# A change to a kernel

A Trainium2 kernel in Tile. Each change is traced through the code before it is run; then its result is given, and at the end why.

## The inputs

From the reference program:

~~~python
D_MODEL = 1024
BATCH = 1
SEQ = 512
DEPTH = 2
SSM_GROUP_CH = 16
SSM_GROUPS = D_MODEL // 32
SSM_WIDTH = SSM_GROUPS * SSM_GROUP_CH
SSM_STATE = 64
DT_MIN = 1e-3
DT_MAX = 1e-1
EIG_CLIP = 1e-4
HEAD_DIM = 64
ATTN_HEADS = D_MODEL // 128
ATTN_WIDTH = ATTN_HEADS * HEAD_DIM
Q_BLOCK = 128
N_IN = SSM_WIDTH + 3 * ATTN_WIDTH + ATTN_HEADS + 2 * D_MODEL
D_FF = ((8 * D_MODEL + 3 * 256 - 1) // (3 * 256)) * 256
N_MOD = 6
RMS_EPS = 1e-6
kernel_name = "hybrid_s5_fox_gated_block"
_drawn_inputs = setup_inputs
def setup_inputs(seed: int = 0) -> dict:
    key = jax.random.key(seed)
    ks = jax.random.split(key, 32)
    f32 = jnp.float32
    nrm = lambda k, shape, s: jax.random.normal(k, shape, f32) * s
    L, D, G, P, H = DEPTH, D_MODEL, SSM_GROUPS, SSM_STATE, SSM_GROUP_CH
    lam_im0 = jnp.pi * jnp.arange(P, dtype=f32)
    return {
        "x": nrm(ks[0], (BATCH, SEQ, D), 1.0),
        "c": nrm(ks[1], (BATCH, D), 1.0),
        "w_ada": nrm(ks[2], (L, D, N_MOD * D), 0.5 * D ** -0.5),
        "b_ada": nrm(ks[3], (L, N_MOD * D), 0.02),
        "g_pre_mix": 1.0 + nrm(ks[4], (L, D), 0.02),
        "g_post_mix": 1.0 + nrm(ks[5], (L, D), 0.02),
        "g_pre_ffn": 1.0 + nrm(ks[6], (L, D), 0.02),
        "g_post_ffn": 1.0 + nrm(ks[7], (L, D), 0.02),
        "w_in": nrm(ks[8], (L, D, N_IN), D ** -0.5),
        "lam_re": -0.5 + nrm(ks[9], (L, G, P), 0.01),
        "lam_im": lam_im0 + nrm(ks[10], (L, G, P), 0.01),
        "log_dt": jax.random.uniform(ks[11], (L, G), f32, math.log(DT_MIN), math.log(DT_MAX)),
        "b_re": nrm(ks[12], (L, G, P, H), (2 * H) ** -0.5),
        "b_im": nrm(ks[13], (L, G, P, H), (2 * H) ** -0.5),
        "c_re": nrm(ks[14], (L, G, H, P), (2 * P) ** -0.5),
        "c_im": nrm(ks[15], (L, G, H, P), (2 * P) ** -0.5),
        "d_skip": nrm(ks[16], (L, SSM_WIDTH), 1.0),
        "w_glu": nrm(ks[17], (L, SSM_WIDTH, SSM_WIDTH), SSM_WIDTH ** -0.5),
        "b_glu": nrm(ks[18], (L, SSM_WIDTH), 0.02),
        "b_f": jax.random.uniform(ks[19], (L, ATTN_HEADS), f32, 1.0, 5.0),
        "w_pa": nrm(ks[20], (L, SSM_WIDTH, D), SSM_WIDTH ** -0.5),
        "w_pb": nrm(ks[21], (L, ATTN_WIDTH, D), ATTN_WIDTH ** -0.5),
        "w_o": nrm(ks[22], (L, D, D), D ** -0.5),
        "w_ffn_gate": nrm(ks[23], (L, D, D_FF), D ** -0.5),
        "w_ffn_up": nrm(ks[24], (L, D, D_FF), D ** -0.5),
        "w_ffn_down": nrm(ks[25], (L, D_FF, D), D_FF ** -0.5),
    }
def setup_inputs(seed=0):
    import zlib
    import numpy as np
    out = dict(_drawn_inputs(seed))
    spreads = {}
    factors = {'g_pre_mix': 5.599,
     'g_post_mix': 6.293,
     'g_pre_ffn': 5.119,
     'g_post_ffn': 6.879,
     'lam_re': 64.0,
     'lam_im': 11.197,
     'log_dt': 15.536,
     'b_re': 20.527,
     'b_im': 20.955,
     'c_re': 20.299,
     'c_im': 18.779,
     'b_glu': 8.0}
    for name, (base, spread) in spreads.items():
        noise = np.random.default_rng([zlib.crc32(name.encode()), seed]).standard_normal(out[name].shape)
        drawn = base * np.exp(spread * noise) if base else spread * noise
        out[name] = __import__('jax').numpy.asarray(drawn.astype(out[name].dtype))
    for name, factor in factors.items():
        out[name] = (out[name] * factor).astype(out[name].dtype)
    return out
~~~

## The kernel

This version passes the check below. Parts that the changes do not touch are left out, as marked.

~~~python
import contextlib
import numpy as np
import concourse.bacc as bacc
import concourse.bass as bass
import concourse.tile as tile
from concourse import mybir
from concourse.bass_utils import run_bass_kernel_spmd
from concourse.masks import make_identity
F32 = mybir.dt.float32
F32R = mybir.dt.float32r
BF16 = mybir.dt.bfloat16
I32 = mybir.dt.int32
AF = mybir.ActivationFunctionType
ALU = mybir.AluOpType
PSUM = bass.MemoryType.PSUM
L, S, D, FF = 2, 512, 1024, 2816
KT = D // 128
FT = FF // 128
H = 8
NP = 16
ROUND = 12582912.0
VB_ADA, VG1, VG2, VG3, VG4, VBG, VBF, VD = 0, 48, 56, 64, 72, 80, 84, 85
NV = 89
class Weave:
    def __init__(self, tc):
        self.tc = tc
        self.t = 0.0
        self.side = []
    def add(self, gen, delay=0.0, lift=0):
        self.side.append([self.t + delay, gen, lift])
    def step(self, e):
        try:
            with self.tc.high_priority(offset=e[2]) if e[2] else contextlib.nullcontext():
                e[0] = self.t + next(e[1])
        except StopIteration:
            self.side.remove(e)
    def poll(self):
        for e in list(self.side):
            if e[0] <= self.t:
                self.step(e)
    def wait(self, cond):
        while not cond():
            e = min(self.side, key=lambda e: e[0])
            self.t = max(self.t, e[0])
            self.step(e)
    def run(self, jobs, look=11.0, ring=3):
        i, ahead, held, got = 0, 0.0, 0, []
        for k, (cost, (_, n), prep, body) in enumerate(jobs):
# ... lines 49 to 58 left out
def trunk(tc, a, out, dbg=None):
    nc = tc.nc
    v, g, sc, te = nc.vector, nc.gpsimd, nc.scalar, nc.tensor
    W = Weave(tc)
    def mm(o, lhsT, rhs, **kw):
        te.matmul(o, lhsT, rhs, **kw)
        n = rhs.free_size()
        if any(kw.get("tile_position", (0, 0))):
            W.t += 0.025
        else:
            W.t += n / 2400 * (1 if rhs.dtype != F32 else 2 if kw.get("is_transpose") else 4)
    with contextlib.ExitStack() as ctx:
        ctx.enter_context(tc.manual_schedule(engines={mybir.EngineType.PE}))
        cp = ctx.enter_context(tc.tile_pool(name="cp", bufs=1))
        wp = ctx.enter_context(tc.tile_pool(name="wp", bufs=2))
        bp = ctx.enter_context(tc.tile_pool(name="bp", bufs=1))
        qp = ctx.enter_context(tc.tile_pool(name="qp", bufs=11))
        tp = ctx.enter_context(tc.tile_pool(name="tp", bufs=4))
        sp = ctx.enter_context(tc.tile_pool(name="sp", bufs=4))
        pg = ctx.enter_context(tc.tile_pool(name="pg", bufs=4, space=PSUM))
        ps = ctx.enter_context(tc.tile_pool(name="ps", bufs=2, space=PSUM))
        def slot(i, dt=F32, name="b", shape=(128, 4, 512)):
            return bp.tile(list(shape), dt, tag=f"slot{i}", name=name)
        def quad(shape=(128, 2, 512), dt=F32, name="p"):
            return qp.tile(list(shape), dt, tag="quad", name=name)
        def tmp(shape=(128, 512), dt=F32, name="t"):
            return tp.tile(list(shape), dt, tag="tmp", name=name)
        def ch(name="c"):
            return tp.tile([128, 2, 256], F32, tag="ch", name=name, bufs=4)
        def half(name="f"):
            return tp.tile([128, 256], F32, tag="half", name=name, bufs=3)
        def gps(name="gp"):
            return pg.tile([128, 512], F32, tag="g", name=name)
        def mps(name="mp"):
            return ps.tile([128, 512], F32, tag="m", name=name)
        def aps(name="ap"):
            return ps.tile([128, 512], F32, tag="s", name=name)
        xT = cp.tile([128, KT, S], F32, name="xT")
        vec = cp.tile([128, L, NV], F32, name="vec")
        lam = cp.tile([128, 3, L * NP], F32, name="lam")
        cc = cp.tile([128, KT], F32, name="cc")
# ... lines 100 to 104 left out
        ident = cp.tile([128, 128], F32, name="ident")
        make_identity(nc, ident)
        ones = cp.tile([128, 32], F32, name="ones")
        g.memset(ones, 1.0)
        eye4 = cp.tile([128, 128], F32, name="eye4")
# ... lines 110 to 112 left out
        cond = cp.tile([128, KT], F32, name="cond")
        sc.activation(cond, cc, AF.Silu)
        mod = cp.tile([128, L, 48], F32, name="mod")
        modg = cp.tile([128, L, 4, 8], F32, name="modg")
        hbg = cp.tile([128, L, 4], F32, name="hbg")
        v.tensor_scalar(hbg, vec[:, :, VBG:VBG + 4], 0.5, None, ALU.mult)
        have = set()
        def derive(l, m, c0, c1):
            sl = mod[:, l, 8 * m + c0:8 * m + c1]
            def gv(at):
                return vec[:, l, at + c0:at + c1]
            if m == 1:
# ... lines 125 to 151 left out
        def ada_later(ns, pace):
            for n in ns:
                l, m = divmod(n, 6)
                for hf in range(2):
                    acc = sp.tile([128, 512], F32, tag="acc", name="acc", bufs=1)
                    for q in range(4):
                        w = wp.tile([128, 1024], F32, tag="wraw", name="aw", bufs=3)
                        nc.sync.dma_start(w, a["w_ada"][n - 2, hf, q])
                        for i in range(2):
                            kt = 2 * q + i
                            wk = w[:, 512 * i:512 * i + 512]
                            if kt == 0:
                                v.tensor_scalar(acc, wk, cond[:, 0:1], None, ALU.mult)
                            else:
                                v.scalar_tensor_tensor(acc, wk, cond[:, kt:kt + 1], acc, ALU.mult, ALU.add)
                        yield pace if q < 3 else pace + 2.0
                    p = aps("adap")
                    av = acc.rearrange("p (m j i) -> p m j i", m=4, j=4)
                    for j in range(4):
                        mm(p[32 * j:32 * j + 32, 0:128], ones, av[:, :, j, :], start=True, stop=True,
                           tile_position=(0, 32 * j))
                    tr = tmp([128, 128], name="adat")
                    v.transpose(tr, p[:, 0:128])
                    c0, c1 = 4 * hf, 4 * hf + 4
                    v.tensor_tensor(mod[:, l, 8 * m + c0:8 * m + c1],
                                    tr.rearrange("p (m r) -> p m r", r=32)[:, :, 0],
                                    vec[:, l, 8 * m + c0:8 * m + c1], ALU.add)
                    derive(l, m, c0, c1)
        def unit(src, n=1024, at=None, lo_eng=None, pin=False):
            raw = wp.tile([128, 1024], F32, tag="wraw", name="wraw", bufs=3)
            nc.sync.dma_start(raw[:, 0:n], src)
            if at is None:
                w = wp.tile([128, 2, 1024], F32R, tag="wpair", name="wpair", bufs=3)
# ... lines 185 to 192 left out
        def at_quads():
            return quad([128, 1024], F32R, "khi"), quad([128, 1024], F32R, "klo")
        def at_slot(i):
            t = slot(i, F32R, "kept", (128, 2, 1024))
            return t[:, 0], t[:, 1]
        ALL = slice(0, 512)
        HALF = (slice(0, 256), slice(256, 512))
        def gemm(p, w, xs, kts, off=0, first=True, last=True, cs=ALL):
            hi, lo = w
            n = len(kts)
            for i, kt in enumerate(kts):
                c = off + 128 * i
                xh, xl = (x[:, cs] for x in xs(kt))
                mm(p[:, cs], hi[:, c:c + 128], xh, start=(first and i == 0), stop=False)
                mm(p[:, cs], hi[:, c:c + 128], xl, start=False, stop=False)
                mm(p[:, cs], lo[:, c:c + 128], xh, start=False, stop=(last and i == n - 1))
                if cs is ALL or i % 2:
                    W.poll()
        def split_x(hi, lo, src):
            sc.copy(hi, src)
            v.tensor_tensor(lo, src, hi.bitcast(F32), ALU.subtract)
        def kpair(ts):
            return lambda kt: (ts[0][kt // 4][:, kt % 4], ts[1][kt // 4][:, kt % 4])
        H_PRIO = [300, 200, 100, 0]
        X_ENG = "vvgg"
        def rms_sums(sqs, n):
# ... lines 219 to 225 left out
            m, y, t1, t2 = (sp.tile([128, nt], F32, tag=x, name=x, bufs=2) for x in ("nm", "ny", "nt", "nu"))
            yi = sp.tile([128, nt], I32, tag="nyi", name="nyi", bufs=2)
# ... lines 228 to 240 left out
        def rms_rows(yf, n):
            y, f = yf
            q = mps("rbp")
            for t in range(n // 128):
                mm(q[:, 128 * t:128 * t + 128], y[:, t:t + 1].to_broadcast([128, 128]), ident,
                   is_transpose=True, start=True, stop=True)
            return q, f
        def rms_bcast(rows, n):
            rb = half("rb") if n == 256 else tmp(name="rb")
            sc.mul(rb, rows[0][:, 0:n], rows[1])
            return rb
        def add_sq(acc, src, k, e=None):
            n = src.shape[-1]
            if k == 0:
                sc.activation(acc, src, AF.Square)
            else:
                t = half("sqt") if n == 256 else tmp(name="sqt")
                sc.activation(t, src, AF.Square)
                (e or g).tensor_tensor(acc, acc, t, ALU.add)
        def new_h(r):
            t = [slot(i, F32R, "h") for i in r]
            return [t[0], t[2]], [t[1], t[3]]
# ... lines 263 to 288 left out
            def __init__(self, r):
                self.r, self.hs, self.made = r, None, [0, 0]
            def ready(self, hf, j=4):
                W.wait(lambda: self.made[hf] >= j)
# ... lines 293 to 338 left out
        def y_tile(l, which, ys, acc, p, m, k, cs):
            gi = 1 if which == 0 else 3
            if which:
                o = ys[m // 4][:, m % 4, cs]
                v.tensor_tensor(o, p[:, cs], o, ALU.add)
                add_sq(acc[:, cs], o, k, v if cs is not ALL else None)
                sc.activation(o, o, AF.Copy, scale=modg[:, l, gi, m:m + 1])
                return
            sc.activation(ys[m // 4][:, m % 4, cs], p[:, cs], AF.Copy, scale=modg[:, l, gi, m:m + 1])
            add_sq(acc[:, cs], p[:, cs], k, v if k > 5 else None)
        def small(name):
            return cp.tile([128, L * NP], F32, name=name)
        bank = []
        def sm():
            t, n = bank
            bank[1] = n + 1
            return t[n % 64 // 32][:, n % 32]
        def TT(x, y, op):
            o = sm()
            v.tensor_tensor(o, x, y, op)
            return o
        def TS(x, s1, op0, s2=None, op1=None):
            o = sm()
            if op1 is None:
                v.tensor_scalar(o, x, s1, None, op0)
            else:
                v.tensor_scalar(o, x, s1, s2, op0, op1)
            return o
        def STT(x, s, y, op0, op1):
            o = sm()
            v.scalar_tensor_tensor(o, x, s, y, op0, op1)
            return o
        def rnd(x, scale):
            k = TS(x, scale, ALU.mult)
            k = TS(k, ROUND, ALU.add)
            return TS(k, ROUND, ALU.subtract)
# ... lines 375 to 388 left out
        def cmul(xr, xi, yr, yi):
            re = TT(TT(xr, yr, ALU.mult), TT(xi, yi, ALU.mult), ALU.subtract)
            im = TT(TT(xr, yi, ALU.mult), TT(xi, yr, ALU.mult), ALU.add)
            return re, im
        def unitize(xr, xi):
            n = TT(TT(xr, xr, ALU.mult), TT(xi, xi, ALU.mult), ALU.add)
            f = TS(n, -0.5, ALU.mult, 1.5, ALU.add)
            return TT(xr, f, ALU.mult), TT(xi, f, ALU.mult)
        rho4 = small("rho4")
        f0 = [small("f0r"), small("f0i")]
        lpw = [cp.tile([128, L * NP, 3], F32, name=f"lpw{i}") for i in range(2)]
        lpn = [cp.tile([128, L * NP, 3], F32, name=f"lpn{i}") for i in range(2)]
        lpd = [cp.tile([128, L * NP, 4], F32, name=f"lpd{i}") for i in range(2)]
        head = cp.tile([128, 2, L * NP, 8], F32, name="head")
        phs = [[small(f"ph{k}{i}") for i in range(2)] for k in range(4)]
        def ssm_small():
            bank[:] = [[quad([128, 32, L * NP], name="bank") for _ in range(2)], 0]
            held = quad([128, 32, L * NP], name="held")
            lre = held[:, 0]
            v.tensor_scalar(lre, lam[:, 0], -1e-4, None, ALU.min)
# ... lines 409 to 428 left out
            v.tensor_copy(e, expf(ar))
            yield
            p = TS(z, 1.0 / 362880, ALU.mult)
            for c in (-1.0 / 5040, 1.0 / 120, -1.0 / 6):
# ... lines 433 to 441 left out
            v.tensor_copy(c1[1], ci)
            yield
            lp = [[lpd[i][:, :, 3 - k] for i in range(2)] for k in range(4)]
            for i in range(2):
# ... lines 446 to 450 left out
            for k in range(3):
                for i in range(2):
                    v.tensor_copy(lpw[i][:, :, k], lp[k][i])
                    v.tensor_scalar(lpn[i][:, :, k], lp[k][i], -1.0, None, ALU.mult)
            yield
            n = TT(TT(lre, lre, ALU.mult), TT(lam[:, 1], lam[:, 1], ALU.mult), ALU.add)
            inv = sm()
# ... lines 458 to 464 left out
            e2 = TT(e, e, ALU.mult)
            v.tensor_tensor(rho4, e2, e2, ALU.mult)
            cr, ci = unitize(*cmul(c1[0], c1[1], c1[0], c1[1]))
            v.memset(head[:, 0, :, 0], 1.0)
            v.memset(head[:, 1, :, 0], 0.0)
            for k in range(7):
                cr, ci = unitize(*cmul(cr, ci, cr, ci))
                if k < 3:
                    rotate(v, head, [cr, ci], 1 << k, L * NP)
                else:
                    v.tensor_copy(phs[k - 3][0], cr)
                    v.tensor_copy(phs[k - 3][1], ci)
        def rotate(e, tab, ph, n, npr):
            sh = [128, 2, npr, n]
            pb = [x.unsqueeze(1).unsqueeze(3).to_broadcast(sh) for x in ph]
            xy = quad([128, 2, 2, npr, n], name="rt")
            x, y = xy[:, 0], xy[:, 1]
            src = tab[:, :, :, 0:n]
            e.tensor_tensor(x, src, pb[0], ALU.mult)
            e.tensor_tensor(y, src, pb[1], ALU.mult)
            e.tensor_tensor(tab[:, 0, :, n:2 * n], x[:, 0], y[:, 1], ALU.subtract)
            e.tensor_tensor(tab[:, 1, :, n:2 * n], x[:, 1], y[:, 0], ALU.add)
        def ssm_quarter(l, q, st):
            ps4 = slice(NP * l + 4 * q, NP * l + 4 * q + 4)
            C = quad([128, 1024], name="C")
            bc = C[:, 0:256].rearrange("p (k a b) -> p k a b", k=4, a=4)
            b0 = C[:, 256:512].rearrange("p (k a g b) -> p k a g b", k=2, a=4, g=2)
            cxy = C[:, 512:768].rearrange("p (i k a b) -> p i k a b", i=2, k=2, a=4)
            cf = C[:, 768:896].rearrange("p (k a b) -> p k a b", k=2, a=4)
            nc.sync.dma_start(bc, a["bc"][:, l, q])
            def halves(tile, k0, k1):
                for h in range(2):
                    yield slice(64 * h, 64 * h + 64), tile[64 * h:64 * h + 64, :, k0:k1, h, :]
            def pmul(e, w, pw, pn, n, re, im, k0):
                sh = [128, 4, n, 16]
                wb = [w[:, i].unsqueeze(2).to_broadcast(sh) for i in range(2)]
                pb = [x[:, ps4].unsqueeze(3).to_broadcast(sh) for x in pw]
                qb = [x[:, ps4].unsqueeze(3).to_broadcast(sh) for x in pn]
                xy = quad([128, 4, 4, n, 16], name="pm")
                e.tensor_tensor(xy[:, 0], wb[0], pb[0], ALU.mult)
                e.tensor_tensor(xy[:, 1], wb[1], pb[1], ALU.mult)
                e.tensor_tensor(xy[:, 2], wb[0], qb[1], ALU.mult)
                e.tensor_tensor(xy[:, 3], wb[1], qb[0], ALU.mult)
                for pr, o in halves(re, k0, k0 + n):
                    e.tensor_tensor(o, xy[pr, 0], xy[pr, 1], ALU.subtract)
                for pr, o in halves(im, k0, k0 + n):
                    e.tensor_tensor(o, xy[pr, 2], xy[pr, 3], ALU.add)
            B = quad([128, 2, 4, 4, 2, 16], name="B")
            g.memset(B, 0.0)
            pmul(g, bc[:, 0:2], lpd, lpd, 4, B[:, 0], B[:, 1], 0)
            v.memset(b0, 0.0)
            for h in range(2):
                pr = slice(64 * h, 64 * h + 64)
                v.tensor_copy(b0[pr, :, :, h, :], bc[pr, 0:2])
            f = [f0[i][:, ps4].unsqueeze(1).unsqueeze(3).to_broadcast([128, 2, 4, 16]) for i in range(2)]
            v.tensor_tensor(cxy[:, 0], bc[:, 2:4], f[0], ALU.mult)
            v.tensor_tensor(cxy[:, 1], bc[:, 2:4], f[1], ALU.mult)
            v.tensor_tensor(cf[:, 0], cxy[:, 0, 0], cxy[:, 1, 1], ALU.subtract)
            v.tensor_tensor(cf[:, 1], cxy[:, 0, 1], cxy[:, 1, 0], ALU.add)
            G = quad([128, 2, 4, 4, 2, 16], name="G")
            g.memset(G, 0.0)
            pmul(v, cf, lpw, lpn, 3, G[:, 0], G[:, 1], 1)
            for h in range(2):
                pr = slice(64 * h, 64 * h + 64)
                v.tensor_copy(G[pr, 0, :, 0, h, :], cf[pr, 0])
                v.tensor_scalar(G[pr, 1, :, 0, h, :], cf[pr, 1], -1.0, None, ALU.mult)
            T = quad([128, 2, 4, 128], name="T")
            g.tensor_copy(T[:, :, :, 0:8], head[:, :, ps4])
            for k in range(4):
                rotate(g, T, [phs[k][i][:, ps4] for i in range(2)], 8 << k, 4)
            yield WAIT["b"][l]
            blt = quad([128, 2, 4, 128], name="blt")
            for i in range(2):
                p = mps("bltp")
                for j in range(4):
                    mm(p[:, 128 * j:128 * j + 128], B[:, i, j].rearrange("p a b c -> p (a b c)"),
                       ident, is_transpose=True, start=True, stop=True)
                sc.copy(blt[:, i].rearrange("p a b -> p (a b)"), p)
            yield WAIT["g"][l]
            M = quad([128, 2, 4, 128], name="M")
            g.memset(M[:, 0], 0.0)
            p = mps("mtp")
            for im in range(2):
                for j in range(4):
                    mm(p[32 * j:32 * j + 32, 0:128], b0[:, im, j].rearrange("p b c -> p (b c)"),
                       G[:, im, j].rearrange("p a b c -> p (a b c)"), start=(im == 0), stop=(im == 1),
                       tile_position=(0, 32 * j))
            row = C[:, 896:1024]
            v.scalar_tensor_tensor(row, eye4, vec[:, l, VD + q:VD + q + 1], p[:, 0:128], ALU.mult, ALU.add)
            for r in range(4):
                for j in range(4):
                    sc.copy(M[32 * r:32 * r + 32, 0, j, 32 * r:128], row[32 * j:32 * j + 32, 0:128 - 32 * r])
            while "U" not in st:
                yield 0.5
            U = st["U"]
            S_ = []
            for i in range(2):
                p = aps("sp")
                for j in range(4):
                    mm(p[:, 128 * j:128 * j + 128], blt[:, i, j], U[:, 4 * q + j], start=True, stop=True)
                S_.append(p)
            tq = [T[:, i].rearrange("p a b -> p (a b)") for i in range(2)]
            w, x = quad(name="w"), quad(name="rx")
            v.tensor_tensor(w[:, 0], S_[0], tq[0], ALU.mult)
            v.tensor_tensor(x[:, 1], S_[0], tq[1], ALU.mult)
            v.tensor_tensor(x[:, 0], S_[1], tq[1], ALU.mult)
            v.tensor_tensor(w[:, 1], S_[1], tq[0], ALU.mult)
            v.tensor_tensor(w[:, 0], w[:, 0], x[:, 0], ALU.add)
            v.tensor_tensor(w[:, 1], w[:, 1], x[:, 1], ALU.subtract)
            for i in range(2):
                for j in range(4):
                    pr = NP * l + 4 * q + j
                    o = w[:, i, 128 * j:128 * j + 128]
                    v.tensor_tensor_scan(o, rho4[:, pr:pr + 1].to_broadcast([128, 128]), o, 0.0,
                                         ALU.mult, ALU.add)
            X, x = quad([128, 2, 4, 128], name="X"), quad([128, 2, 4, 128], name="rx")
            g.memset(X[:, :, :, 0:1], 0.0)
            sv = [w[:, i].rearrange("p (a b) -> p a b", a=4)[:, :, 0:127] for i in range(2)]
            tv = [T[:, i, :, 0:127] for i in range(2)]
            Xs, xs = [X[:, i, :, 1:128] for i in range(2)], [x[:, i, :, 0:127] for i in range(2)]
            v.tensor_tensor(Xs[0], sv[0], tv[0], ALU.mult)
            v.tensor_tensor(xs[0], sv[1], tv[1], ALU.mult)
            v.tensor_tensor(Xs[0], Xs[0], xs[0], ALU.subtract)
            v.tensor_tensor(Xs[1], sv[0], tv[1], ALU.mult)
            v.tensor_tensor(xs[1], sv[1], tv[0], ALU.mult)
            v.tensor_tensor(Xs[1], Xs[1], xs[1], ALU.add)
            if q < 3:
                W.add(ssm_quarter(l, q + 1, st))
            yield WAIT["x"][l]
            p = mps("yp")
            for j in range(4):
                o = p[:, 128 * j:128 * j + 128]
                mm(o, U[:, 4 * q + j], M[:, 0, j], start=True, stop=False)
                for i in range(2):
                    mm(o, X[:, i, j], G[:, i, j].rearrange("p a b c -> p (a b c)"), start=False, stop=(i == 1))
            zn = M[:, 1].rearrange("p j (a b) -> p j a b", a=4)
            sc.activation(zn.rearrange("p j a b -> p a j b"),
                          p.rearrange("p (a j b) -> p a j b", a=4, j=4), AF.Gelu_apprx_tanh)
            yield WAIT["z"][l]
            p = mps("ztp")
            for j in range(4):
                mm(p[:, 128 * j:128 * j + 128], M[:, 1, j], ident, is_transpose=True, start=True, stop=True)
            z = st["z"]
            sc.copy(z[:, q].rearrange("p (c j) -> p j c", j=4), p.rearrange("p (j c) -> p j c", j=4))
            st["nz"] = q + 1
            if (l, q) == (0, 3):
                W.add(ada_later([2, 3, 4], 4.0))
        def u_chunks(st, un, u_slot):
            U = slot(u_slot, name="U", shape=(128, NP, 128))
            for q in range(4):
                p = mps("utp")
                for j in range(4):
                    mm(p[:, 128 * j:128 * j + 128], un[:, 4 * q + j].rearrange("p a b -> p (a b)"),
                       ident, is_transpose=True, start=True, stop=True)
                sc.copy(U[:, 4 * q:4 * q + 4].rearrange("p a b -> p (a b)"), p)
                if q < 3:
                    yield 1.2
            yield 1.5
            st["U"] = U
        jobs = []
        def job(cost, n, prep, body):
            jobs.append((cost, (n, n) if isinstance(n, int) else n, prep, body))
        def tok_part(p, w, hx, q, lhs_cols, ks=(0, 1)):
            for kk in ks:
                kt = 2 * q + kk
                wh, wl = (x[:, 512 * kk:512 * kk + 512] for x in w)
                for t in range(4):
                    xh, xl = (lhs_cols(x, t) for x in hx(kt))
                    mm(p[t], xh, wh, start=(kt == 0), stop=False)
                    mm(p[t], xh, wl, start=False, stop=False)
                    mm(p[t], xl, wh, start=False, stop=(kt == KT - 1))
                    if t % 2:
                        W.poll()
        def tok_jobs(src, st, lhs_cols, evac):
            box = []
            def body(q, w):
                if q == 0:
                    box.extend(gps("tokp") for _ in range(4))
                tok_part(box, w, st["hx"], q, lhs_cols)
                if q == 3:
                    evac(box)
            for q in range(4):
                job(5.2, 1, lambda q=q: unit(src[q]), lambda w, q=q: body(q, w))
        def chunk_cols(x, j):
            return x.rearrange("p (c j) -> p j c", j=4)[:, j]
        def u_done(st, R, p):
            un = slot(R[7], name="un", shape=(128, NP, 4, 32))
            for j in range(4):
                sc.copy(un[:, :, j], p[j].rearrange("p (a b) -> p a b", b=32))
            W.add(u_chunks(st, un, R[8]), 1.0)
        def qk_evac(st, m, p, cs):
            if m < 4:
                sc.activation(st["q"][:, m, cs], p[:, cs], AF.Copy, scale=-0.125)
            else:
                sc.copy(st["k"][:, m - 4, cs], p[:, cs])
        def qk_src(l, m):
            return a["w_q"][l, m] if m < 4 else a["w_k"][l, m - 4]
        def start_ssm(l, R, st):
            st["z"] = slot(R[9], name="z")
            st["nz"] = 0
            W.add(ssm_quarter(l, 0, st), SSMD if l == 0 else 0.0)
        def forget(l, st, fw):
            p = gps("fp")
            for kt in range(KT):
                xh, xl = st["hx"](kt)
                mm(p, fw[:, kt], xh, start=(kt == 0), stop=False)
                mm(p, fw[:, kt], xl, start=False, stop=(kt == KT - 1))
            fa, fb, fc = (tmp([8, 512], name=n) for n in ("fa", "fb", "fc"))
            sc.activation(fb, p[32:40, :], AF.Identity, bias=vec[32:40, l, VBF:VBF + 1])
            v.tensor_tensor(fa, p[0:8, :], fb, ALU.add)
# ... lines 675 to 678 left out
            v.tensor_tensor(fa, fa, fb, ALU.subtract)
            v.tensor_tensor_scan(fc, ones[0:8, 0:1].to_broadcast([8, 512]), fa, 0.0, ALU.mult, ALU.add)
            st["cum"] = tc.dram_tile([8, 512], F32, name=f"cumd{l}")
            nc.sync.dma_start(st["cum"], fc)
        def f_weights(l):
            fraw = sp.tile([128, KT, 8], F32, tag="fraw", name="fraw", bufs=1)
            nc.sync.dma_start(fraw, a["w_f"][l])
            fw = wp.tile([128, KT, 128], F32R, tag="wraw", name="fw", bufs=3)
            g.memset(fw.bitcast(F32), 0.0)
            sc.copy(fw[:, :, 0:8], fraw)
            v.tensor_tensor(fw[:, :, 32:40], fraw, fw[:, :, 0:8].bitcast(F32), ALU.subtract)
            return fw
        def attention(l, st):
# ... lines 692 to 694 left out
            def decay(hp):
                cb = cbs[hp] = [tmp(name="cb") for _ in range(2)]
                for e in range(2):
                    nc.sync.dma_start(cb[e], st["cum"][2 * hp + e:2 * hp + e + 1, :].to_broadcast([128, 512]))
# ... lines 699 to 712 left out
            def scores(hp, i):
# ... lines 714 to 728 left out
                for e in range(2):
                    s = ss[e]
                    mn, rs, rr = (sp.tile([128, 1], F32, tag=t, name=t) for t in ("mn", "rs", "rr"))
# ... lines 732 to 737 left out
            def turn(i, sx):
                n = 128 * (i + 1)
                pt = quad(name="pt")
                for e in range(2):
                    tps = mps("tps")
                    for j in range(i + 1):
                        mm(tps[:, 128 * j:128 * j + 128], sx[:, e, 128 * j:128 * j + 128], ident,
                           is_transpose=True, start=True, stop=True)
                    sc.copy(pt[:, e, 0:n], tps[:, 0:n])
                return pt
            def output(hp, i, pt):
                if i == 3:
                    ah.append(quad(dt=F32R, name="ah"))
                o = gps("ops")
                for j in range(i + 1):
                    for e in range(2):
                        h = 2 * hp + e
                        mm(o[64 * e:64 * e + 64, 0:128], vs[:, j, 64 * h:64 * h + 64],
                           pt[:, e, 128 * j:128 * j + 128], start=(j == 0), stop=(j == i),
                           tile_position=(0, 64 * e))
                cs = slice(128 * i, 128 * i + 128)
                split_x(ah[hp][:, 0, cs], ah[hp][:, 1, cs], o[:, 0:128])
# ... lines 760 to 794 left out
        def mix_jobs(l, R, st, done, nxt):
            def f_job(at):
                if at == FP[l]:
                    job(3.5, 0, lambda: f_weights(l), lambda fw: forget(l, st, fw))
            for m in range(done, 8):
                def body(w, m=m):
                    p = gps("qkp")
                    gemm(p, w, st["hx"], range(KT))
                    qk_evac(st, m, p, ALL)
                job(5.2, 1, lambda m=m: unit(qk_src(l, m)), body)
                f_job(m)
            def v_evac(p):
                st["v"] = slot(R[6], name="v")
                for t in range(4):
                    sc.copy(st["v"][:, t], p[t])
# ... lines 810 to 812 left out
            def ga_body(w, m):
                if m == 0:
                    t = slot(R[7], name="ma")
                    ma.extend(t[:, i] for i in range(4))
                if m >= 4:
                    ma.append(tp.tile([128, 512], F32, tag="ch", name="ma", bufs=4))
                p = gps("gap")
                gemm(p, w, st["hx"], range(KT))
                sc.activation(ma[m], p, AF.Tanh, scale=0.5)
# ... lines 822 to 849 left out
            def pa_body(w, m0):
                for i in range(2):
                    p = gps("pap")
                    gemm(p, w, lambda kt: (yh[kt], yl[kt]), range(4), off=512 * i)
                    o = ma[m0 + i]
                    v.scalar_tensor_tensor(o, o, 1.0, p, ALU.add, ALU.mult)
                if m0 == 6:
                    st["pa"] = True
            sgs = []
            def gb_body(w, m):
                if m % 4 == 0:
                    t = slot(R[8 + m // 4], name="sg")
                    sgs.extend(t[:, i] for i in range(4))
                p = gps("gbp")
                gemm(p, w, st["hx"], range(KT))
                sc.activation(sgs[m], p, AF.Tanh, scale=0.5)
# ... lines 866 to 889 left out
            def wo_end(p, hf, m, k, end):
                y_tile(l, 0, o_st["y"], o_st["acc"], p, m, k, HALF[hf])
                if end:
                    W.add(finish(l, 0, o_st["y"], o_st["acc"], hf, nxt), WAIT["y"][0])
            def wo_four(ws):
                W.wait(lambda: (l, 2) in have)
                o_st["y"] = [slot(R[4 + i], name="y") for i in range(2)]
                o_st["acc"] = tmp(name="sq")
                p = [gps("wop") for _ in range(4)]
                for k0, k1 in ((0, 6), (6, 8)):
                    for m in range(4):
                        o_st[m] = ws[m]
                        gemm(p[m], [x[:, 128 * k0:] for x in ws[m]], kpair(ms), range(k0, k1),
                             first=(k0 == 0), last=(k1 == KT), cs=HALF[0])
                for m in range(4):
                    wo_end(p[m], 0, m, m, False)
            def wo_body(w, hf, m, k, end):
                if hf == 0:
                    o_st[m] = w
                p = gps("wop")
                gemm(p, o_st[m], kpair(ms), range(KT), cs=HALF[hf])
                wo_end(p, hf, m, k, end)
            def wo_unit(m):
                return unit(a["w_o"][l, m], at=at_slot(R[{0: 6, 2: 8, 5: 7, 6: 9}[m]]) if m in (0, 2, 5, 6) else at_quads(),
                            lo_eng=eng[LO_O[m]])
            job(10.4, 0, lambda: [wo_unit(m) for m in range(4)], wo_four)
            for m in range(4, 8):
                job(2.6, 0, lambda m=m: wo_unit(m), lambda w, m=m: wo_body(w, 0, m, m, m == 7))
            for k, m in enumerate((1, 0, 5, 3, 2, 6, 4, 7)):
                job(2.6, 0, None, lambda _, k=k, m=m: wo_body(None, 1, m, k, k == 7))
        def ffn_jobs(l, R, prev, nxt):
            act = {}
            def hx(kt):
                return kpair(prev.hs)(kt)
            def new_act(f):
                if f == 4 or f >= 16:
                    act[f] = quad(dt=F32R, name="act")
                    return
                n = f if f < 4 else f - 1 if f < 8 else f - 8
                if n % 2 == 0:
                    t = slot(R[n // 2], F32R, "act", (128, 2, 2, 512))
                    act[f], act[f + 1] = t[:, 0], t[:, 1]
            def silu(pa, cs):
                t = tmp([128, cs.stop - cs.start], name="sil")
                sc.activation(t, pa[:, cs], AF.Silu)
                return t
            def joined(f, t, pb, cs):
                t2 = tmp([128, cs.stop - cs.start], name="actf")
                v.tensor_tensor(t2, t, pb[:, cs], ALU.mult)
                split_x(act[f][:, 0, cs], act[f][:, 1, cs], t2)
            kept = {}
            def pair_first(ws, hf):
                cs = HALF[hf]
                if hf == 0:
                    kept[0], kept[1] = ws[0:2], ws[2:4]
                    for f in range(4):
                        new_act(f)
                p = [[gps("gtp"), gps("upp")] for f in range(2)]
                for j in range(4):
                    prev.ready(hf, j + 1)
                    for f in range(2):
                        for i in range(2):
                            kts = range(2 * j, 2 * j + 2)
                            gemm(p[f][i], [x[:, 256 * j:] for x in kept[f][i]], hx, kts, first=(j == 0),
                                 last=(j == 3), cs=cs)
                    W.poll()
                for f in range(2):
                    joined(f, silu(p[f][0], cs), p[f][1], cs)
            def one(f, ws, cs):
                pa = gps("gtp")
                gemm(pa, ws[0], hx, range(KT), cs=cs)
                t = silu(pa, cs)
                pb = gps("upp")
                gemm(pb, ws[1], hx, range(KT), cs=cs)
                joined(f, t, pb, cs)
            def kept_one(f, ws, hf):
                if hf == 0:
                    kept[f] = ws
                    if f == 4:
                        new_act(f)
                one(f, kept[f], HALF[hf])
            def gu(f, at):
                return [unit(a[w][l, f], at=at[i]() if at[i] else None, lo_eng=eng[LO_F[f][i]])
                        for i, w in enumerate(("w_gate", "w_up"))]
            def in_r(i):
                return lambda: at_slot(R[i])
            job(10.4, (1, 0), lambda: gu(0, [at_quads, at_quads]) + gu(1, [at_quads, None]), lambda ws: pair_first(ws, 0))
            job(5.2, (2, 0), lambda: gu(4, [None, None]), lambda ws: kept_one(4, ws, 0))
            job(5.2, 0, lambda: gu(2, [at_quads, at_quads]), lambda ws: kept_one(2, ws, 0))
            job(5.2, 0, lambda: gu(3, [in_r(2), in_r(3)]), lambda ws: kept_one(3, ws, 0))
            job(10.4, (0, 1), None, lambda _: pair_first(None, 1))
            job(5.2, (0, 2), None, lambda _: kept_one(4, None, 1))
            job(5.2, 0, None, lambda _: kept_one(2, None, 1))
            job(5.2, 0, None, lambda _: kept_one(3, None, 1))
            box = {}
            def gate(w, f):
                p = gps("gtp")
                gemm(p, w, hx, range(KT))
                box[f] = silu(p, ALL)
                if f == 6 and l == 0:
                    W.add(ada_later(range(5, 12), 3.6))
            def up(w, f):
                new_act(f)
                p = gps("upp")
                gemm(p, w, hx, range(KT))
                joined(f, box.pop(f), p, ALL)
            d_st = {}
            def ax(kt):
                return act[kt][:, 0], act[kt][:, 1]
            def d_unit(m, k0, k1, at=None):
                return unit(a["w_down"][l, m, :, 128 * k0:128 * k1], 128 * (k1 - k0), at=at)
            def down_first(w, m):
                if m == 0:
                    d_st["y"] = [slot(R[4 + j], name="y") for j in range(2)]
                p = gps("dnp")
                gemm(p, w, ax, range(8))
                sc.copy(d_st["y"][m // 4][:, m % 4], p)
            for f in range(5, FT):
                job(5.2, 1, lambda f=f: unit(a["w_gate"][l, f]), lambda w, f=f: gate(w, f))
# ... lines 1009 to 1013 left out
            def down(w, m, i, k, cs):
                if (m, i) == (0, 0):
                    W.wait(lambda: (l, 5) in have)
                    d_st["acc"] = tmp(name="sq")
                if i == 0:
                    box["p"] = gps("dnp")
                k0, k1 = cuts[i]
                gemm(box["p"], w, ax, range(k0, k1), first=(i == 0), last=(i == 1), cs=cs)
                if i == 1:
                    y_tile(l, 1, d_st["y"], d_st["acc"], box["p"], m, k, cs)
# ... lines 1024 to 1027 left out
            def half_down(w, hf, m, i, end):
                if hf == 0:
                    dk[m, i] = w
                down(dk[m, i], m, i, m, HALF[hf])
                if end:
                    W.add(finish(l, 1, d_st["y"], d_st["acc"], hf, nxt), WAIT["y"][1])
            def kept_at(m, i):
                return at_slot(R[2 * m - 2 + i]) if m < 6 else at_quads() if m == 6 else None
            for hf in range(2):
                for m in range(4, KT):
                    for i in range(2):
                        job(2.3, (hf == 0, hf) if m == 7 else 0,
                            None if hf else lambda m=m, i=i: d_unit(m, *cuts[i], at=kept_at(m, i)),
                            lambda w, hf=hf, m=m, i=i: half_down(w, hf, m, i, (m, i) == (7, 1)))
        def first_jobs(l, R, prev, st):
            kept = {}
            def first4(ws, hf):
                cs = HALF[hf]
                if hf == 0:
                    st["q"] = slot(R[4], name="q")
                    for m in range(4):
                        kept[m] = ws[m]
                p = [gps("qkp") for _ in range(4)]
                for j in range(4):
                    prev.ready(hf, j + 1)
                    for m in range(4):
                        gemm(p[m], [x[:, 256 * j:] for x in kept[m]], st["hx"], range(2 * j, 2 * j + 2),
                             first=(j == 0), last=(j == 3), cs=cs)
                for m in range(4):
                    qk_evac(st, m, p[m], cs)
            def body(w, hf, m):
                if (hf, m) == (0, 4):
                    st["k"] = slot(R[5], name="k")
                if hf == 0:
                    kept[m] = w
                p = gps("qkp")
                gemm(p, kept[m], st["hx"], range(KT), cs=HALF[hf])
                qk_evac(st, m, p, HALF[hf])
            def w_unit(m):
                return unit(qk_src(l, m), at=at_slot(R[m]) if m > 5 else None if m == 2 else at_quads(), lo_eng=eng[LO_Q[m]])
            for hf in range(2):
                job(10.4, ((1, 0), (0, 1))[hf], None if hf else lambda: [w_unit(m) for m in range(4)],
# ... lines 1070 to 1073 left out
            tok_jobs(a["w_u"][l], st, chunk_cols, lambda p: u_done(st, R, p))
        WARM = [40, 20, 0, 0, 0]
        SSMQ = [1, 1, 0, 2]
        smalls = ssm_small()
        ACQ = 0
        FP = [3, 34]
        ORD = [0, 0, 0]
        eng = {"g": g, "v": v}
        LO_F = ["gv", "gv", "gg", "gg", "vv"]
        LO_O = "vgvgvvvg"
        LO_Q = "gggggggg"
        NXT = 0
        SSMD = 25.0
        w_next = None
        WAIT = {"h": (8.0, 8.0), "y": (2.0, 2.0), "f": (8.0, 8.0), "b": (13.0, 14.0), "g": (2.0, 2.0), "x": (13.0, 13.0),
                "z": (5.0, 6.0), "s": (4.2, 4.2), "t": (5.0, 5.6), "o": (2.6, 2.6), "m": (3.0, 3.0), "n": (2.5, 2.5)}
        R = list(range(10))
        st = {}
        def warm(n):
            if n:
                p = mps("warm")
                for _ in range(n):
                    mm(p[:, 0:128], ident, ident, start=True, stop=True)
        warm(WARM[0])
        acc = [tmp(name="sq") for _ in range(2)]
        for k in range(KT):
            e = k % 2
            t = acc[e] if k < 2 else tmp(name="sqt")
            if e and k < 7:
                v.tensor_tensor(t, xT[:, k], xT[:, k], ALU.mult)
            else:
# ... lines 1105 to 1114 left out
        for q in range(4):
# ... lines 1116 to 1119 left out
            if q < ACQ:
                w = w_next or unit(a["w_u"][0, q], lo_eng=g)
                with tc.issue_after(ic):
                    w_next = unit(a["w_u"][0, q + 1], lo_eng=g)
            else:
                w = w_next or unit(a["w_u"][0, q], lo_eng=g)
                w_next = None
            warm(WARM[q + 1])
            if q < 3 and ORD[q] == 0:
                ada_first(q + 1)
            tok_part(pu, w, st["hx"], q, chunk_cols, (0,))
            if q < 3 and ORD[q] == 1:
                ada_first(q + 1)
            tok_part(pu, w, st["hx"], q, chunk_cols, (1,))
# ... lines 1134 to 1137 left out
        for l in range(L):
# ... lines 1139 to 1146 left out
            R = R[6:10] + R[0:6]
        W.run(jobs)
        W.wait(lambda: not W.side)
def pack(inp):
    f = {k: np.asarray(x) for k, x in inp.items()}
    o = {}
    def tiles(w):
        l, k, m = w.shape
        w = w.reshape(l, k // 128, 128, m // 128, 128).transpose(0, 3, 2, 1, 4)
        return np.ascontiguousarray(w.reshape(l, m // 128, 128, k))
    def pairs(w):
        t = tiles(w)
        l, m, p, k = t.shape
        t = t.reshape(l, m // 2, 2, p, k).transpose(0, 1, 3, 2, 4)
        return np.ascontiguousarray(t.reshape(l, m // 2, p, 2 * k))
    def wide(w):
        w = w.reshape(L, 4, 2, 128, 512).transpose(0, 1, 3, 2, 4)
        return np.ascontiguousarray(w.reshape(L, 4, 128, 1024))
# ... lines 1165 to 1186 left out
    vec = np.zeros((128, L, NV), np.float32)
    def cols(at, w):
        n = w.shape[1] // 128
        vec[:, :, at:at + n] = w.reshape(L, n, 128).transpose(2, 0, 1)
# ... lines 1191 to 1199 left out
    def gs(w):
        w = w.reshape((L, NP, 2, 64) + w.shape[3:])
        w = np.moveaxis(w, (2, 3), (0, 1))
        return w.reshape((128,) + w.shape[2:])
# ... lines 1204 to 1210 left out
def kernel(**inputs):
# ... lines 1212 to 1214 left out
    for name, arr in packed.items():
        arrays[f"in_{name}_dram"] = arr
        args[name] = nc.dram_tensor(f"in_{name}_dram", arr.shape, mybir.dt.from_np(arr.dtype),
                                    kind="ExternalInput").ap()
    out = nc.dram_tensor("out_0_dram", (128, KT, S), F32, kind="ExternalOutput").ap()
# ... lines 1220 to 1225 left out
~~~

## The check

Each version is built for the chip and then run in the instruction-level simulator with its race detector on. The run must end, and the outputs must be finite and agree with the reference within bounds. A version can fail by a data race, a semaphore race, a deadlock, NaN or inf, wrong values, a read of memory that it has not written, or a refusal by the build. The simulator fills memory that was never written with NaN and refuses most reads of bytes that still belong to an earlier tile. Tile gives a tile its slot at its first write; tiles of one tag take their slots in the order in which the code first writes them, while other ready work may be reordered; a deadlock over slots is found when the kernel is built.

## Change 1, to the kernel above

~~~diff
--- before.py
+++ after.py
@@ -484,7 +484,7 @@
             e.tensor_tensor(y, src, pb[1], ALU.mult)
             e.tensor_tensor(tab[:, 0, :, n:2 * n], x[:, 0], y[:, 1], ALU.subtract)
             e.tensor_tensor(tab[:, 1, :, n:2 * n], x[:, 1], y[:, 0], ALU.add)
-        def ssm_quarter(l, q, st):
+        def ssm_consts(l, q):
             ps4 = slice(NP * l + 4 * q, NP * l + 4 * q + 4)
             C = quad([128, 1024], name="C")
             bc = C[:, 0:256].rearrange("p (k a b) -> p k a b", k=4, a=4)
@@ -549,11 +549,38 @@
                     mm(p[32 * j:32 * j + 32, 0:128], b0[:, im, j].rearrange("p b c -> p (b c)"),
                        G[:, im, j].rearrange("p a b c -> p (a b c)"), start=(im == 0), stop=(im == 1),
                        tile_position=(0, 32 * j))
-            row = C[:, 896:1024]
+            row = tmp([128, 128], name="row")
             v.scalar_tensor_tensor(row, eye4, vec[:, l, VD + q:VD + q + 1], p[:, 0:128], ALU.mult, ALU.add)
             for r in range(4):
                 for j in range(4):
                     sc.copy(M[32 * r:32 * r + 32, 0, j, 32 * r:128], row[32 * j:32 * j + 32, 0:128 - 32 * r])
+            sc.copy(M[:, 1], rho4[:, ps4].unsqueeze(2).to_broadcast([128, 4, 128]))
+            g.memset(M[:, 1, :, 0:1], 0.0)
+            return (blt, G, T, M), (B.rearrange("p i a b c d -> p i (a b c d)"), C.rearrange("p (i a) -> p i a", i=2))
+        saved = []
+        def ssm_ahead(l):
+            for q in range(4):
+                kept, _ = yield from ssm_consts(l, q)
+                at = tc.dram_tile([4, 128, 1024], F32, name=f"ssm{q}")
+                for i, t in enumerate(kept):
+                    g.dma_start(at[i], t.rearrange("p a b c d e -> p (a b c d e)" if i == 1 else "p a b c -> p (a b c)"))
+                saved.append(at)
+                yield WAIT["a"]
+        def ssm_load(q):
+            t = [quad([128, 2, 4, 4, 2, 16] if i == 1 else [128, 2, 4, 128], name=n)
+                 for i, n in enumerate(("blt", "G", "T", "M"))]
+            for i in (0, 2, 3, 1):
+                nc.sync.dma_start(t[i].rearrange("p a b c d e -> p (a b c d e)" if i == 1 else "p a b c -> p (a b c)"),
+                                  saved[q][i])
+            spare = quad(name="w"), quad(name="rx")
+            for x in spare:
+                g.memset(x[:, 0, 0:1], 0.0)
+            return t, spare
+        def ssm_quarter(l, q, st):
+            if l == 0:
+                (blt, G, T, M), spare = yield from ssm_consts(l, q)
+            else:
+                (blt, G, T, M), spare = st.pop("ssm", None) or ssm_load(q)
             while "U" not in st:
                 yield 0.5
             U = st["U"]
@@ -564,20 +591,19 @@
                     mm(p[:, 128 * j:128 * j + 128], blt[:, i, j], U[:, 4 * q + j], start=True, stop=True)
                 S_.append(p)
             tq = [T[:, i].rearrange("p a b -> p (a b)") for i in range(2)]
-            w, x = quad(name="w"), quad(name="rx")
+            w, x = spare
             v.tensor_tensor(w[:, 0], S_[0], tq[0], ALU.mult)
             v.tensor_tensor(x[:, 1], S_[0], tq[1], ALU.mult)
             v.tensor_tensor(x[:, 0], S_[1], tq[1], ALU.mult)
             v.tensor_tensor(w[:, 1], S_[1], tq[0], ALU.mult)
             v.tensor_tensor(w[:, 0], w[:, 0], x[:, 0], ALU.add)
             v.tensor_tensor(w[:, 1], w[:, 1], x[:, 1], ALU.subtract)
+            rho = M[:, 1].rearrange("p a b -> p (a b)")
             for i in range(2):
-                for j in range(4):
-                    pr = NP * l + 4 * q + j
-                    o = w[:, i, 128 * j:128 * j + 128]
-                    v.tensor_tensor_scan(o, rho4[:, pr:pr + 1].to_broadcast([128, 128]), o, 0.0,
-                                         ALU.mult, ALU.add)
-            X, x = quad([128, 2, 4, 128], name="X"), quad([128, 2, 4, 128], name="rx")
+                v.tensor_tensor_scan(w[:, i], rho, w[:, i], 0.0, ALU.mult, ALU.add)
+            if l and q < 3:
+                st["ssm"] = ssm_load(q + 1)
+            X, x = blt, x.rearrange("p i (a b) -> p i a b", a=4)
             g.memset(X[:, :, :, 0:1], 0.0)
             sv = [w[:, i].rearrange("p (a b) -> p a b", a=4)[:, :, 0:127] for i in range(2)]
             tv = [T[:, i, :, 0:127] for i in range(2)]
@@ -589,7 +615,7 @@
             v.tensor_tensor(xs[1], sv[1], tv[0], ALU.mult)
             v.tensor_tensor(Xs[1], Xs[1], xs[1], ALU.add)
             if q < 3:
-                W.add(ssm_quarter(l, q + 1, st))
+                W.add(ssm_quarter(l, q + 1, st), 9.0 if l else 0.0)
             yield WAIT["x"][l]
             p = mps("yp")
             for j in range(4):
@@ -986,6 +1012,8 @@
                 p = gps("gtp")
                 gemm(p, w, hx, range(KT))
                 box[f] = silu(p, ALL)
+                if f == 5 and l == 0:
+                    W.add(ssm_ahead(1))
                 if f == 6 and l == 0:
                     W.add(ada_later(range(5, 12), 3.6))
             def up(w, f):
@@ -1086,7 +1114,8 @@
         SSMD = 25.0
         w_next = None
         WAIT = {"h": (8.0, 8.0), "y": (2.0, 2.0), "f": (8.0, 8.0), "b": (13.0, 14.0), "g": (2.0, 2.0), "x": (13.0, 13.0),
-                "z": (5.0, 6.0), "s": (4.2, 4.2), "t": (5.0, 5.6), "o": (2.6, 2.6), "m": (3.0, 3.0), "n": (2.5, 2.5)}
+                "z": (5.0, 6.0), "s": (4.2, 4.2), "t": (5.0, 5.6), "o": (2.6, 2.6), "m": (3.0, 3.0), "n": (2.5, 2.5),
+                "a": 4.0}
         R = list(range(10))
         st = {}
         def warm(n):
~~~

### Trace

1. The diff, hunk by hunk.
- `ssm_quarter` is split, and its first half becomes `ssm_consts(l, q)`.
- `row` moves from `C[:, 896:1024]` to `tmp([128, 128])` (tag "tmp", 4 slots). `M[:, 1]` gets rho4 broadcast, with column 0 of each group zeroed. The return value is (blt, G, T, M) plus B and C reshaped as spares.
- `ssm_ahead(1)` builds four quarters and stores them by `g.dma_start` into DRAM tiles `ssm0..3`. `ssm_load` reads them back into six "quad" tiles (11 slots).
- `w, x` become the spares. Eight scans become two. `X` becomes `blt`. In layer 1 the next load is issued inside the current quarter.
- The next quarter is added after 9.0 in layer 1. `ssm_ahead` is added at gate f == 5 of layer 0. `WAIT["a"]` is new.

2. Scan values. Before, each of the four j groups scanned 128 elements with a start of 0.0. Now one scan covers 512. Does state leak between groups? `g.memset(M[:, 1, :, 0:1], 0.0)` sets the multiplier to 0 at elements 0, 128, 256 and 384, so the state there is w itself, which is what rho·0 + w gave. For element 130, group j = 1, the multiplier is `rho4[:, ps4]` column 1, i.e. pair NP*l + 4q + 1, the old `pr`. The values agree.

3. Lifetime of `M[:, 1]`. It later holds `zn`, written by the Gelu activation. The scans read it earlier in the code on VectorE, and Tile tracks that write-after-read. `M[:, 0]` is zeroed and then filled from `row` as before. All 512 elements of `M[:, 1]` are written by `sc.copy` before the column memset, so the DMA out of M reads no unwritten byte.

4. Layer 0 spares. B is [128, 2, 4, 4, 2, 16] and flattens to [128, 2, 512]. C is [128, 1024] and becomes [128, 2, 512]. Is any content still wanted when `w` and `x` are written? B is last read by the bltp transposes; `bc` and `cf` by the products; `b0` by the mtp matmuls. All come earlier in the code, so they are tracked as write-after-read. With `row` in its own tile, C holds nothing needed later.

5. `X = blt`. Last reads of blt are the S_ matmuls. `g.memset(X[:, :, :, 0:1], 0.0)` and the Xs writes follow and cover columns 0 and 1..127, so the yp matmuls read complete data. `x` now serves twice: its first contents are consumed by the `w` addition and the `w` subtraction before `xs[0]` overwrites it, on the same engine with tracked dependences. In the ahead path blt is stored before anyone overwrites it.

6. DRAM round trip. `at` is [4, 128, 1024]; each kept tile flattens to 4·4·2·16·2 = 1024 or 2·4·128 = 1024. Index 1 is G in both `kept` and `ssm_load`, so patterns and order match. The DMAs are plain fp32 copies. `st["cum"]` already goes through a `dram_tile` and comes back, with Tile ordering the read after the write. The Trainium skill's DMA page says a dependent DMA needs a wait on the first one's completion; Tile generates that wait from the tile access history.

7. Is `saved[q]` filled when `ssm_load(q)` runs? `ssm_ahead` takes 14 + 2 + 4 = 20 per quarter, about 80 in all. From gate f = 5 there are 17 pairs of 10.4, about 177, before the later down jobs and layer 1. All four entries exist by then.

8. Quads during the ahead path. The kept FFN weights fall due before f = 5 by job order; act 4 holds one slot. `ssm_consts` holds C, B, G, T, blt and M, plus one or two transients (pm, rt): 7 to 9 of 11. The acts for f ≥ 16 come 11 pairs later, at least 114, after the 80. No shortage there. `row` passes through tmp beside sil and actf, which are mostly short-lived.

9. Quads in layer 1. Quarter q at time t holds 6 and loads 6 more: 12 against 11. Is that a deadlock? w, rx and T of q are freed by VectorE work that needs no further quad, leaving X, G and M. The memset of the last spare can wait; `g.memset(X…)` comes later in the code, but only PE is under `manual_schedule`, so GpSimd work that is ready can go first.

10. The next quarter starts at t + 9, before yp of q at t + 13. Then q holds 3, q+1 holds 3 after its VectorE work, and q+2 wants 6: 12. The last spare waits for yp(q). PE order: yp(q) at t + 13 precedes S_ of q+2 at t + 18. When S_(q+2) runs: M of q, X/G/M of q+1, six of q+2, i.e. 10. Fits.

11. Last trip: quarter 3 is loaded at t + 18. Holders are M(q0), three of q1, three of q2 and six new, i.e. 13. ztp(q0) at t + 19 and yp(q1) at t + 22 free three; S_ of quarter 3 is at t + 27. Again the PE releases stand in front of the PE user, and 10 or so are held. No cycle.

12. Does other PE work in that window need a quad behind the waiting spare? Attention's `pt` and `ah` would: a `pt` queued behind rx, consumed on PE before yp(q), would close a cycle. Layer 1's forget is at `FP` = 34, while the quarters now span about 27 + 13 after U, during the v and early ga jobs, which use wpair. The encoding of 34 and the start of attention are left out, so overlap is not shown. The 8 at_quads of `wo` come later still.

13. Quads in layer 0. After X, a quarter keeps X, G and M, as before; C and B live a little longer, but the separate w, rx, X and rx are gone, so the peak is lower.

14. `row` in layer 0 shares the tag tmp with attention's `cb` pairs. If four `cb` tiles held every slot, `row` would wait for scores to finish with one pair; yp, which needs `M[:, 0]`, is emitted about 13 later, so attention work would stand before it on PE. When `decay` is called is left out. The cycle needs all four slots held across that whole gap, which no printed line shows.

15. Operands. The broadcast source of `sc.copy` and the memsets are SBUF only; GpSimd touches no PSUM. `w[:, i]` and `rho` start at partition 0. The spares' first-element memsets are followed by full writes of both halves, so nothing unwritten is read. `st.pop("ssm", None) or ssm_load(q)` covers q = 0.

16. Weighing. Values, writers and shapes close. The riskiest new access is the layer 1 prefetch of six quads above 11 slots; `yield WAIT["x"][l]` (13) against two delays of 9.0 puts each releasing matmul before the PE user that needs it. What remains is a possible slot deadlock through attention (quad or tmp) in unprinted lines. The forecast is a pass.

Verdict before the run: it passes the check (chance of passing: 70 in 100).

### Result

The version passed the check. It also gave the right result on a Trainium2 chip.

## Why change 1 passed

A near version deadlocked:

~~~text
DeadlockException: Deadlock detected!
Tile wpair_8951 (needed by I-8952, InstTensorCopy from kernel.py::187) is waiting for a slot of tag 'wpair' (without tag= or offset=, a tile's tag is its name) of pool 'wp' (bufs=3); all of that tag's slots are held by wpair_8627, wpair_8685, wpair_8854.
Tile rx_8772 (needed by I-8775, InstTensorTensor from kernel.py::609) is waiting for a slot of tag 'quad' of pool 'qp' (bufs=11); all of that tag's slots are held by G_8498, G_8721, G_8764, M_8500, M_8723, M_8766, T_8722, T_8765, X_8728, X_8771, w_8753.
[cut]
~~~

From that version to this one (the hunks that bear on the fault; 2 others are left out):

~~~diff
--- before.py
+++ after.py
@@ -573,10 +573,13 @@
                 nc.sync.dma_start(t[i].rearrange("p a b c d e -> p (a b c d e)" if i == 1 else "p a b c -> p (a b c)"),
                                   saved[q][i])
-            return t
+            spare = quad(name="w"), quad(name="rx")
+            for x in spare:
+                g.memset(x[:, 0, 0:1], 0.0)
+            return t, spare
         def ssm_quarter(l, q, st):
             if l == 0:
-                blt, G, T, M = yield from ssm_consts(l, q)
+                (blt, G, T, M), spare = yield from ssm_consts(l, q)
             else:
-                blt, G, T, M = st.pop("ssm", None) or ssm_load(q)
+                (blt, G, T, M), spare = st.pop("ssm", None) or ssm_load(q)
             while "U" not in st:
                 yield 0.5
@@ -589,5 +592,5 @@
                 S_.append(p)
             tq = [T[:, i].rearrange("p a b -> p (a b)") for i in range(2)]
-            w, x = quad(name="w"), quad(name="rx")
+            w, x = spare
             v.tensor_tensor(w[:, 0], S_[0], tq[0], ALU.mult)
             v.tensor_tensor(x[:, 1], S_[0], tq[1], ALU.mult)
@@ -601,5 +604,5 @@
             if l and q < 3:
                 st["ssm"] = ssm_load(q + 1)
-            X, x = quad([128, 2, 4, 128], name="X"), quad([128, 2, 4, 128], name="rx")
+            X, x = blt, x.rearrange("p i (a b) -> p i a b", a=4)
             g.memset(X[:, :, :, 0:1], 0.0)
             sv = [w[:, i].rearrange("p (a b) -> p a b", a=4)[:, :, 0:127] for i in range(2)]
@@ -613,5 +616,5 @@
             v.tensor_tensor(Xs[1], Xs[1], xs[1], ALU.add)
             if q < 3:
-                W.add(ssm_quarter(l, q + 1, st))
+                W.add(ssm_quarter(l, q + 1, st), 9.0 if l else 0.0)
             yield WAIT["x"][l]
             p = mps("yp")
~~~

The tight place is layer 1: a running quarter prefetches the next one into the 11 "quad" slots. What keeps it right is that `spare = quad(name="w"), quad(name="rx")`, with its `g.memset(x[:, 0, 0:1], 0.0)`, gives the two work tiles their slots at load, and that `X, x = blt, x.rearrange(...)` reuses tiles already held. After `st["ssm"] = ssm_load(q + 1)` the running quarter claims no further "quad" slot. Its VectorE work can therefore end and release T, w and rx.

In the near version `w, x = quad(name="w"), quad(name="rx")` was claimed at use, and X and a second rx came after the prefetch. The message shows rx_8772, needed by the TensorTensor I-8775, waiting for a slot while G_8764, T_8765 and M_8766, likely the prefetched next quarter, hold slots. Likely X_8771, w_8753, G_8721, T_8722 and M_8723 belong to the stuck quarter that needs rx_8772, and X_8728, G_8498 and M_8500 to the one before it, whose yp had not run.

That version also started the next quarter with no delay, so its S_ matmuls came ahead of the earlier yp, emitted 13.0 later, on the manually ordered PE. Here 9.0 per quarter puts yp (13) before S_ of the quarter after next (18). The deciding rule, slots at first write in code order, is the checker's; which single change suffices was not run.

The trace in hindsight. Step 9 decided it: "VectorE work that needs no further quad". Steps 10 and 11 add the PE order; recounted, 3+3+6 = 12, then 1+3+6 = 10, and 1+3+3+6 = 13, less three = 10.

At least three details are false. Step 1, "reads them back into six": `ssm_load` reads four tiles back; the other two of the six are the spares, which are only memset. Step 4, "`bc` and `cf` by the products": `cf` is last read by the copy and `tensor_scalar` into G. Step 8, "plus one or two transients (pm, rt): 7 to 9": six plus one or two is 7 or 8; 9 needs act 4 as well. None alters the outcome.

Step 7's 10.4 per pair rests on left-out `up` jobs, and steps 12 and 14 rest on left-out attention lines. The pass settles their doubts: no quad or tmp cycle through attention was found.

To carry over. When a change prefetches the next stage into a shared slot ring, check that the running stage claims no slot of that ring after the prefetch, and that the matmuls releasing the slots the prefetch waits for come on PE before those that need the waiting tiles.
